# Reworked inverse-standard-deviation refinement on the vector engine, with its new scratch tile and a tidy of unused names

A Trainium2 kernel in raw Bass, reviewed for correctness before it was run.

## The reference

~~~python
import math
import jax, jax.numpy as jnp
from jax import lax
import numpy as np
D_MODEL = 1024
BATCH = 1
SEQ = 256
DEPTH = 1
DEC_BATCH = 1
DEC_SEQ = 64
PAST_LEN = 128
CHUNK = 64
QBLOCK = 128
GLA_HEADS = 4
GLA_DK = D_MODEL // 8
GLA_DV = D_MODEL // 4
GLA_LOW_RANK = 16
GLA_TAU = 16.0
SB_HEADS = 16
SB_DH = D_MODEL // SB_HEADS
N_GROUPS = 4
EXPERTS_PER_GROUP = 8
N_EXPERTS = N_GROUPS * EXPERTS_PER_GROUP
TOP_K_IN_GROUP = 2
EXPERT_FF = D_MODEL // 2
DEEPNORM_ALPHA = (2.0 * DEPTH) ** 0.25
DEEPNORM_BETA = (8.0 * DEPTH) ** -0.25
LN_EPS = 1e-5
GLA_QK = GLA_HEADS * GLA_DK
GLA_V = GLA_HEADS * GLA_DV
SB_W = SB_HEADS * SB_DH
IN_SPLITS = (GLA_QK, GLA_QK, GLA_V, GLA_V, GLA_LOW_RANK, SB_W, SB_W, SB_W, D_MODEL, D_MODEL)
IN_WIDTH = sum(IN_SPLITS)
IN_OFFSETS = tuple(int(o) for o in np.cumsum(IN_SPLITS)[:-1])
kernel_name = "streaming_gla_stickbreak_hmoe"
def layer_norm(x, g=None, b=None):
    xf = x.astype(jnp.float32)
    mu = xf.mean(-1, keepdims=True)
    var = jnp.square(xf - mu).mean(-1, keepdims=True)
    y = (xf - mu) * lax.rsqrt(var + LN_EPS)
    if g is not None:
        y = y * g.astype(jnp.float32) + b.astype(jnp.float32)
    return y.astype(x.dtype)
def rms_norm_heads(o, g):
    of = o.astype(jnp.float32)
    y = of * lax.rsqrt(jnp.mean(jnp.square(of), -1, keepdims=True) + LN_EPS) * g.astype(jnp.float32)
    return y.astype(o.dtype)
def gla_chunked(q, k, v, log_a, s0):
    bsz, t, h, dk = q.shape
    dv = v.shape[-1]
    c = CHUNK if t % CHUNK == 0 else t
    n = t // c
    def to_chunks(a):
        return a.reshape(bsz, n, c, h, a.shape[-1]).transpose(1, 0, 2, 3, 4)
    causal = jnp.tril(jnp.ones((c, c), dtype=bool))
    def step(s, inp):
        qc, kc, vc, lc = inp
        qf, kf, vf = qc.astype(jnp.float32), kc.astype(jnp.float32), vc.astype(jnp.float32)
        b = jnp.cumsum(lc, axis=1)
        o_inter = jnp.einsum('bthk,bhkv->bthv', qf * jnp.exp(b), s)
        diff = b[:, :, None] - b[:, None, :]
        decay = jnp.exp(jnp.where(causal[None, :, :, None, None], diff, -jnp.inf))
        scores = jnp.einsum('bthk,bshk,btshk->bhts', qf, kf, decay)
        o_intra = jnp.einsum('bhts,bshv->bthv', scores, vf)
        b_last = b[:, -1]
        s_new = jnp.exp(b_last)[..., None] * s + jnp.einsum(
            'bshk,bshv->bhkv', kf * jnp.exp(b_last[:, None] - b), vf)
        return s_new, o_inter + o_intra
    s_fin, o = lax.scan(step, s0.astype(jnp.float32),
                        (to_chunks(q), to_chunks(k), to_chunks(v), to_chunks(log_a)))
    o = o.transpose(1, 0, 2, 3, 4).reshape(bsz, t, h, dv)
    return o.astype(v.dtype), s_fin.astype(s0.dtype)
def stick_breaking(q, k, v, q_off):
    bsz, tq, h, d = q.shape
    tk = k.shape[1]
    blk = QBLOCK if tq % QBLOCK == 0 else tq
    nb = tq // blk
    qb = q.reshape(bsz, nb, blk, h, d).transpose(1, 0, 2, 3, 4)
    kpos = jnp.arange(tk)
    scale = d ** -0.5
    def one_block(args):
        qi, i = args
        qpos = q_off + i * blk + jnp.arange(blk)
        z = jnp.einsum('bqhd,bkhd->bhqk', qi, k).astype(jnp.float32) * scale
        mask = (kpos[None, :] < qpos[:, None])[None, None]
        log_1mb = jnp.where(mask, jax.nn.log_sigmoid(-z), 0.0)
        rest = lax.cumsum(log_1mb, axis=3, reverse=True) - log_1mb
        weights = jnp.exp(jnp.where(mask, jax.nn.log_sigmoid(z) + rest, -jnp.inf))
        return jnp.einsum('bhqk,bkhd->bqhd', weights.astype(v.dtype), v)
    out = lax.map(one_block, (qb, jnp.arange(nb)))
    return out.transpose(1, 0, 2, 3, 4).reshape(bsz, tq, h, d)
def token_mixer(h, sb_k_past, sb_v_past, gla_s0, p):
    bsz, t, _ = h.shape
    proj = h @ p['w_in']
    (qa, ka, va, ga, lra, qb, kb, vb, gate_a, gate_b) = jnp.split(proj, IN_OFFSETS, axis=-1)
    qa = qa.reshape(bsz, t, GLA_HEADS, GLA_DK) * (GLA_DK ** -0.5)
    ka = ka.reshape(bsz, t, GLA_HEADS, GLA_DK)
    va = va.reshape(bsz, t, GLA_HEADS, GLA_DV)
    log_a = jax.nn.log_sigmoid((lra @ p['w_gla_a2'] + p['b_gla_a']).astype(jnp.float32)) / GLA_TAU
    log_a = log_a.reshape(bsz, t, GLA_HEADS, GLA_DK)
    oa, s_new = gla_chunked(qa, ka, va, log_a, gla_s0)
    oa = rms_norm_heads(oa, p['gla_norm_g']).reshape(bsz, t, GLA_V) * jax.nn.silu(ga)
    qb = qb.reshape(bsz, t, SB_HEADS, SB_DH)
    kb = kb.reshape(bsz, t, SB_HEADS, SB_DH)
    vb = vb.reshape(bsz, t, SB_HEADS, SB_DH)
    k_all = jnp.concatenate([sb_k_past.astype(kb.dtype), kb], axis=1)
    v_all = jnp.concatenate([sb_v_past.astype(vb.dtype), vb], axis=1)
    ob = stick_breaking(qb, k_all, v_all, sb_k_past.shape[1]).reshape(bsz, t, SB_W)
    merged = (jax.nn.sigmoid(gate_a) * (oa @ p['w_branch_a'])
              + jax.nn.sigmoid(gate_b) * (ob @ p['w_branch_b']))
    return merged @ p['w_out'], kb, vb, s_new
def hier_moe(h, p):
    bsz, t, d = h.shape
    tok = h.reshape(-1, d)
    gl = (tok @ p['w_group'] + p['b_group']).astype(jnp.float32)
    pg = jax.nn.softmax(gl, axis=-1)
    gi = jnp.argmax(gl, axis=-1)
    p_top = jnp.take_along_axis(pg, gi[:, None], axis=1)[:, 0]
    el = (tok @ p['w_router'] + p['b_router']).astype(jnp.float32).reshape(-1, N_GROUPS, EXPERTS_PER_GROUP)
    sel = jnp.take_along_axis(el, gi[:, None, None], axis=1)[:, 0]
    vals, idx = lax.top_k(sel, TOP_K_IN_GROUP)
    w2 = jax.nn.softmax(vals, axis=-1) * p_top[:, None]
    eid = gi[:, None] * EXPERTS_PER_GROUP + idx
    combine = jnp.einsum('nk,nke->ne', w2, jax.nn.one_hot(eid, N_EXPERTS, dtype=jnp.float32))
    y = jnp.zeros(tok.shape, jnp.float32)
    for e in range(N_EXPERTS):
        he = jax.nn.silu(tok @ p['w_exp_gate'][e]) * (tok @ p['w_exp_up'][e])
        y = y + combine[:, e:e + 1] * (he @ p['w_exp_down'][e]).astype(jnp.float32)
    return y.astype(h.dtype).reshape(bsz, t, d)
def trunk_layer(x, c, sb_k_past, sb_v_past, gla_s0, p):
    mod = jax.nn.silu(c) @ p['w_cond'] + p['b_cond']
    shift_m, scale_m, gate_m, shift_f, scale_f, gate_f = jnp.split(mod, 6, axis=-1)
    h = layer_norm(x) * (1 + scale_m[:, None]) + shift_m[:, None]
    mix, k_new, v_new, s_new = token_mixer(h, sb_k_past, sb_v_past, gla_s0, p)
    x = layer_norm(DEEPNORM_ALPHA * x + gate_m[:, None] * mix, p['ln1_g'], p['ln1_b'])
    h = layer_norm(x) * (1 + scale_f[:, None]) + shift_f[:, None]
    x = layer_norm(DEEPNORM_ALPHA * x + gate_f[:, None] * hier_moe(h, p), p['ln2_g'], p['ln2_b'])
    return x, k_new, v_new, s_new
def setup_inputs(seed: int = 0) -> dict:
    key = jax.random.key(seed)
    ks = jax.random.split(key, 32)
    f32 = jnp.float32
    nrm = lambda k, shape, s: jax.random.normal(k, shape, f32) * s
    D = D_MODEL
    return {
        "x_prompt": nrm(ks[0], (BATCH, SEQ, D), 1.0),
        "x_sample": nrm(ks[1], (DEC_BATCH, DEC_SEQ, D), 1.0),
        "cache_sb_k": nrm(ks[2], (DEPTH, DEC_BATCH, PAST_LEN, SB_HEADS, SB_DH), 1.0),
        "cache_sb_v": nrm(ks[3], (DEPTH, DEC_BATCH, PAST_LEN, SB_HEADS, SB_DH), 1.0),
        "state_gla": nrm(ks[4], (DEPTH, DEC_BATCH, GLA_HEADS, GLA_DK, GLA_DV), 1.0),
        "c_prompt": nrm(ks[5], (BATCH, D), 1.0),
        "c_sample": nrm(ks[6], (DEC_BATCH, D), 1.0),
        "w_cond": nrm(ks[7], (DEPTH, D, 6 * D), 0.5 * D ** -0.5),
        "b_cond": nrm(ks[8], (DEPTH, 6 * D), 0.02),
        "w_in": nrm(ks[9], (DEPTH, D, IN_WIDTH), D ** -0.5),
        "w_gla_a2": nrm(ks[10], (DEPTH, GLA_LOW_RANK, GLA_QK), GLA_LOW_RANK ** -0.5),
        "b_gla_a": nrm(ks[11], (DEPTH, GLA_QK), 0.1),
        "gla_norm_g": 1.0 + nrm(ks[12], (DEPTH, GLA_HEADS, GLA_DV), 0.02),
        "w_branch_a": nrm(ks[13], (DEPTH, GLA_V, D), DEEPNORM_BETA * GLA_V ** -0.5),
        "w_branch_b": nrm(ks[14], (DEPTH, SB_W, D), DEEPNORM_BETA * SB_W ** -0.5),
        "w_out": nrm(ks[15], (DEPTH, D, D), DEEPNORM_BETA * D ** -0.5),
        "ln1_g": 1.0 + nrm(ks[16], (DEPTH, D), 0.02),
        "ln1_b": nrm(ks[17], (DEPTH, D), 0.02),
        "w_group": nrm(ks[18], (DEPTH, D, N_GROUPS), D ** -0.5),
        "b_group": nrm(ks[19], (DEPTH, N_GROUPS), 0.01),
        "w_router": nrm(ks[20], (DEPTH, D, N_EXPERTS), D ** -0.5),
        "b_router": nrm(ks[21], (DEPTH, N_EXPERTS), 0.01),
        "w_exp_gate": nrm(ks[22], (DEPTH, N_EXPERTS, D, EXPERT_FF), D ** -0.5),
        "w_exp_up": nrm(ks[23], (DEPTH, N_EXPERTS, D, EXPERT_FF), D ** -0.5),
        "w_exp_down": nrm(ks[24], (DEPTH, N_EXPERTS, EXPERT_FF, D), DEEPNORM_BETA * EXPERT_FF ** -0.5),
        "ln2_g": 1.0 + nrm(ks[25], (DEPTH, D), 0.02),
        "ln2_b": nrm(ks[26], (DEPTH, D), 0.02),
    }
def reference(x_prompt, x_sample, cache_sb_k, cache_sb_v, state_gla, c_prompt, c_sample,
              w_cond, b_cond, w_in, w_gla_a2, b_gla_a, gla_norm_g, w_branch_a, w_branch_b,
              w_out, ln1_g, ln1_b, w_group, b_group, w_router, b_router,
              w_exp_gate, w_exp_up, w_exp_down, ln2_g, ln2_b):
    yp, ys = x_prompt, x_sample
    kp_l, vp_l, sp_l, ks_l, vs_l, ss_l = [], [], [], [], [], []
    bp = x_prompt.shape[0]
    for l in range(DEPTH):
        p = dict(w_cond=w_cond[l], b_cond=b_cond[l], w_in=w_in[l], w_gla_a2=w_gla_a2[l],
                 b_gla_a=b_gla_a[l], gla_norm_g=gla_norm_g[l], w_branch_a=w_branch_a[l],
                 w_branch_b=w_branch_b[l], w_out=w_out[l], ln1_g=ln1_g[l], ln1_b=ln1_b[l],
                 w_group=w_group[l], b_group=b_group[l], w_router=w_router[l],
                 b_router=b_router[l], w_exp_gate=w_exp_gate[l], w_exp_up=w_exp_up[l],
                 w_exp_down=w_exp_down[l], ln2_g=ln2_g[l], ln2_b=ln2_b[l])
        empty = jnp.zeros((bp, 0, SB_HEADS, SB_DH), yp.dtype)
        s0 = jnp.zeros((bp, GLA_HEADS, GLA_DK, GLA_DV), yp.dtype)
        yp, kp, vp, sp = trunk_layer(yp, c_prompt, empty, empty, s0, p)
        ys, kss, vss, sss = trunk_layer(ys, c_sample, cache_sb_k[l], cache_sb_v[l], state_gla[l], p)
        kp_l.append(kp); vp_l.append(vp); sp_l.append(sp)
        ks_l.append(kss); vs_l.append(vss); ss_l.append(sss)
    return (yp, ys, jnp.stack(kp_l), jnp.stack(vp_l), jnp.stack(sp_l),
            jnp.stack(ks_l), jnp.stack(vs_l), jnp.stack(ss_l))
_drawn_inputs = setup_inputs
def setup_inputs(seed=0):
    import zlib
    import numpy as np
    out = dict(_drawn_inputs(seed))
    spreads = {}
    factors = {'cache_sb_k': 22.139,
     'cache_sb_v': 8.0,
     'state_gla': 4.096,
     'gla_norm_g': 64.0,
     'ln1_g': 7.808,
     'ln1_b': 7.807,
     'b_group': 64.0,
     'b_router': 64.0,
     'ln2_g': 7.724,
     'ln2_b': 21.631,
     'w_group': 3.601,
     'w_router': 3.616,
     'w_exp_gate': 3.495,
     'w_exp_up': 3.265,
     'w_exp_down': 3.261}
    for name, (base, spread) in spreads.items():
        noise = np.random.default_rng([zlib.crc32(name.encode()), seed]).standard_normal(out[name].shape)
        drawn = base * np.exp(spread * noise) if base else spread * noise
        out[name] = __import__('jax').numpy.asarray(drawn.astype(out[name].dtype))
    for name, factor in factors.items():
        out[name] = (out[name] * factor).astype(out[name].dtype)
    return out
~~~

## The kernel before

This version passed the check below.

Parts that the change does not touch are left out, as marked.

~~~python
from contextlib import ExitStack
import concourse.bass as bass
from concourse import mybir
F32 = mybir.dt.float32
F32R = mybir.dt.float32r
BF16 = mybir.dt.bfloat16
I32 = mybir.dt.int32
ALU = mybir.AluOpType
ACT = mybir.ActivationFunctionType
AXX = mybir.AxisListType.X
P = 128
D = 1024
KT = D // P
SEQ, DSEQ, PAST = 256, 64, 128
T = SEQ + DSEQ
TR = (128, 128, 64)
TC = (slice(0, 128), slice(128, 256), slice(256, 320))
GH, DK, DV = 4, 128, 256
SH, SD = 16, 64
RANK = 16
NG, EPG = 4, 8
E = NG * EPG
FF = 512
FT = FF // P
EPS = 1e-5
ALPHA = 2.0 ** 0.25
TAU = 16.0
NEG = -1e30
FAR = 1e4
SKIP = 100000
SLOTS = 64
OVER = (2 * T) // SLOTS
ROUNDS = -(-T // SLOTS) - 1
CB = 512
CW = KT * CB
DENSE_RING = 2
HI_SLOT, COND_SLOT = 2, 3
RING = 9
LAST_ORDER = (0, 2, 1)
LEVELS = 8
NORM_BANKS = ((3, 4), (1, 2), (3, 4))
NORM_ORDER = (0, 1, 3, 2, 4, 5)
EXTRA = ("cr", "ct", "vat", "vbt")
# ... lines 44 to 88 left out
    return groups, chunks
GROUPS, DENSE = projection_groups()
ND = len(DENSE)
PROJ_BANKS = 3
PROJECTIONS = [n for n, g in enumerate(GROUPS) if g[0] not in EXTRA + ("lra",)]
def group_index(name, i):
    return [g[:2] for g in GROUPS].index((name, i))
def taken_count(upto, engine):
    return sum(g[2] == engine for g in GROUPS[:upto + 1])
def build(nc, a, out):
    ctx = ExitStack()
    with ctx:
        def sb(name, shape, dt=F32, stack=ctx):
            return stack.enter_context(nc.sbuf_tensor(name, shape, dt))
        def sem(name):
            return ctx.enter_context(nc.semaphore(name))
        ident = sb("ident", [P, P])
        ones = sb("ones", [P, P])
        neg_tri = sb("neg_tri", [P, P])
        neg_ones = sb("neg_ones", [P, P])
        tri_strict = sb("tri_strict", [P, P])
        tri_tau = sb("tri_tau", [P, 2 * P])
        ident_b = sb("ident_b", [P, P], BF16)
        mask_sb = sb("mask_sb", [P, 512], BF16)
        slot_iota = sb("slot_iota", [P, SLOTS])
        iota_i = sb("iota_i", [P, SLOTS], I32)
        e_iota = sb("e_iota", [P, 3, E])
        g_iota = sb("g_iota", [P, 3, NG])
        tokval = sb("tokval", [P, 3])
        half_base = sb("half_base", [P, 1])
        valid = sb("valid", [P, 3])
        q_iota = sb("q_iota", [P, 2])
        x_iota = sb("x_iota", [P, OVER])
        cols = sb("cols", [P, 72])
        silu_c = sb("silu_c", [P, KT, 32])
        mod = sb("mod", [P, 6 * KT, 2])
        total = sb("total", [P, GH])
        eps_col = sb("eps_col", [P, 1])
        stats = sb("stats", [P, 12, 12])
        mv = sb("mv", [P, 12, 2])
        rstd = sb("rstd", [P, 12])
        newton = sb("newton", [P, 12])
        wts = sb("wts", [P, 2, 3])
        s0_ = ExitStack()
        w_lo = [sb(f"w_lo{i}", [P, KT, CB], F32R, s0_) for i in range(DENSE_RING)]
        w_hi = sb("w_hi", [P, KT, CB], F32R, s0_)
        s0_.close()
        ring = [sb(f"ring{i}", [P, CW]) for i in range(DENSE_RING + 1)]
        s1 = ExitStack()
        levels = sb("levels", [P, LEVELS, P], F32, s1)
        qa = sb("qa", [P, GH, T], F32, s1)
        ka = sb("ka", [P, GH, T], F32, s1)
        la = sb("la", [P, 3, 512], F32, s1)
        pd = [sb(f"pd{i}", [P, GH, T], F32, s1) for i in range(2)]
        bt = sb("bt", [P, GH, T], F32, s1)
        va = sb("va", [P, 3, D], F32, s1)
        acc = sb("acc", [P, 3, GH, P], F32, s1)
        cross = sb("cross", [P, GH, P], F32, s1)
        s0 = sb("s0", [P, GH, DV], F32, s1)
        s1_ = ExitStack()
        w_lra_hi = sb("w_lra_hi", [P, KT, RANK], F32R, s1_)
        s1_.close()
        mtmp = sb("mtmp", [P, 2, 512], F32, s1)
        mtmp_s = sb("mtmp_s", [DSEQ, GH, DSEQ], F32, s1)
        h_hi = sb("h_hi", [P, KT, T], F32R, s1)
        on = sb("on", [P, 3, D], F32, s1)
        s1_ = ExitStack()
        h_lo1 = sb("h_lo1", [P, KT, T], F32R, s1_)
        s1_.close()
        obT = sb("obT", [P, KT, T], F32, s1)
        ckT = sb("ckT", [P, KT, P], F32, s1)
        cv = sb("cv", [P, D], F32, s1)
        qb = sb("qb", [P, KT, T], F32, s1)
        kb = sb("kb", [P, KT, T + 64], F32, s1)
        vb = sb("vb", [P, 3, D], F32, s1)
        ab = [sb(f"ab{i}", [P, 512], F32, s1) for i in range(2)]
        s1_ = ExitStack()
        sp_lo = [sb(f"sp_lo{i}", [P, 512], F32R, s1_) for i in range(2)]
        s1_.close()
        sp_ = [sb(f"sp{i}", [P, 512], F32, s1) for i in range(2)]
        wgt = [sb(f"wgt{i}", [P, 512], F32, s1) for i in range(2)]
        s1_ = ExitStack()
        w_lra_lo = sb("w_lra_lo", [P, KT, RANK], F32R, s1_)
        s1_.close()
        w_lra = sb("w_lra", [P, KT, RANK], F32, s1)
# ... lines 174 to 189 left out
        m_lo = sb("m_lo", [P, KT, T], F32R, s2_)
        s2_.close()
        ga = sb("ga", [P, KT, T], F32, s2)
        gta = sb("gta", [P, KT, T], F32, s2)
        gtb = sb("gtb", [P, KT, T], F32, s2)
        oa_hi = sb("oa_hi", [P, KT, T], F32R, s2)
        h_lo2 = oa_hi
        s2_ = ExitStack()
        cond_slot = sb("cond_slot", [P, CW], F32, s2_)
        sp_hi = [sb(f"sp_hi{i}", [P, 512], F32R, s2_) for i in range(2)]
        tri_r = sb("tri_r", [P, P], F32R, s2_)
        ones_r = sb("ones_r", [P, P], F32R, s2_)
        s2_.close()
        oa_lo = sb("oa_lo", [P, KT, T], F32R, s2)
        kbtok = sb("kbtok", [P, 3, D], F32, s2)
        s2.close()
        s3 = ExitStack()
        h2T = sb("h2T", [P, KT, T], F32, s3)
        sb("unused", [P, KT, T], F32, s3)
        gmT = sb("gmT", [P, KT, T], F32, s3)
        s3.close()
        ring += [sb(f"ring{i}", [P, CW]) for i in range(DENSE_RING + 1, RING)]
        x1 = sb("x1", [P, 3, D])
        hf = sb("hf", [P, 3, D])
        x2n = hf
        gf_rows = sb("gf_rows", [P, 2, D])
        ones_b = sb("ones_b", [P, P], BF16)
        tri_b = sb("tri_b", [P, P], BF16)
        w_route = sb("w_route", [P, KT, NG + E])
        b_route = sb("b_route", [NG + E, 1])
        lg = sb("lg", [P, 3, NG + E])
        r4 = [sb(f"r4_{i}", [P, 3, NG]) for i in range(4)]
        r32 = [sb(f"r32_{i}", [P, 3, E]) for i in range(3)]
        r1 = sb("r1", [P, 16, 3])
        oh2 = sb("oh2", [P, 3, E])
        chosen = sb("chosen", [P, 3, E], BF16)
        pos = sb("pos", [P, 3, E])
        val = sb("val", [P, 3, E])
        rep = sb("rep", [P, 3, ROUNDS, E], BF16)
        q_rep = sb("q_rep", [P, P])
        flags = sb("flags", [P, 4])
        pick = sb("pick", [P, OVER])
        plan_f = sb("plan_f", [1, 2 * OVER + 1])
        plan_i = sb("plan_i", [1, 2 * OVER + 1], I32)
        first_slot = sb("first_slot", [P, OVER])
        onehot = sb("onehot", [P, 3, SLOTS])
        pcol = sb("pcol", [P, 3])
        vcol = sb("vcol", [P, 3])
        sidx = [sb(f"sidx{i}", [P, 1], I32) for i in range(6)]
        s4 = ExitStack()
        ln1 = sb("ln1", [P, 2, D], F32, s4)
        s4.close()
        xrow = sb("xrow", [P, CB])
        xg = sb("xg", [P, 4, 2, SLOTS])
        gs = sb("gs", [P, FF])
        ystage = [sb(f"ystage{i}", [P, CB]) for i in range(3)]
        he = sb("he", [P, FT, SLOTS])
        diag = ystage[1]
        lgT = xrow[0:NG + E, 0:T]
        comb = [ring[3 + t // 2][:, (t % 2) * 2 * D:(t % 2 + 1) * 2 * D] for t in range(3)]
        ln2 = ring[5][:, 0:2 * D].rearrange("p (a d) -> p a d", a=2)
        ybuf = nc.dram_tensor("expert_rows", [4 * T, CB], F32, kind="Internal").ap()
        bank = [ctx.enter_context(nc.psum_tensor(f"bank{i}", [P, 512], F32)) for i in range(8)]
        names = """const_ready rows_in x_in lra_in misc_in vecs_in x1_in cols_t silu_ready mod_ready xn_ready xn_t h_dve h_act h_pool hi_ready lo_ready lra_hi lra_lo h_moved ob_hi_ready ob_lo_ready cond_in proj_ready taken_act taken_dve xla_ps la_ready b_ps b_ready
            dec_ready exp_ready pd_ready lev_ps lev_taken lev_added kd_ready ke_ready ke_t ket_ready
            st_ps st_ready qe_ready go_ps go_ready ck_t ck_ready z_ready l_ready sp_ready rest_ready w_ready
            o_ready o_taken kb_t kb_tok on_ready on_t oa_ready oa_hi_ready oa_lo_ready sig_ready m_ready m_hi_ready m_lo_ready gm_t gm_added
            norm_ready norm_t h2_dve h2_act lgt_ps lgt_ready lg_ps lg_ready ex_in ex_out rank_in rank_ps pos_ready hb_t hb_ready
            flag_ready xr_ps pick_ready plan_ps plan_ready gfr_in gfr_ps gf_ready onehot_ready gather_ps xrow_ready
            xg_t xg_ready gu_ps gs_ready hrow_ready he_t he_ready down_ps ys_ready scattered0 scattered1 scattered2 index_ps weighted summed_pool gated_pool comb_in0 comb_in1 comb_in2
            vcol_ready pcol_ready fin_ready stored act_chain dve_chain pool_chain gla_stored rstd_ready nrm_sum
            pe_passed pool_passed""".split()
        S = {n: sem(n) for n in names}
        chunk_in = [sem(f"chunk_in{i}") for i in range(RING)]
        class Chain:
            def __init__(self, eng, s):
                self.eng, self.s, self.n = eng, s, 0
            def add(self, ins):
                self.n += 1
                return ins.then_inc(self.s, 1)
            def done(self):
                self.eng.wait_ge(self.s, self.n)
        def consumed(i):
            return S["proj_ready"], max(n for n, g in enumerate(GROUPS) if g[3] == i) + 1
        USED = ("gu_ps", "gu_ps", "down_ps")
        def arrived(i):
            slot = DENSE[i][2]
            return (S["cond_in"] if slot == COND_SLOT else chunk_in[slot]), 16 * sum(c[2] == slot for c in DENSE[:i + 1])
        def base(e):
            return 3 * (-e % 3)
        def expert_use(s, turn):
            before = sum(c[2] == s for c in DENSE) if s <= HI_SLOT else 0
            return 16 * (before + turn + 1)
        USES = [len(range(b, E, 3)) for b in range(3)]
        SRC = {"cond": a["w_cond"][0], "in": a["w_in"][0], "ba": a["w_branch_a"][0], "bb": a["w_branch_b"][0],
               "out": a["w_out"][0]}
        block = ctx.enter_context(nc.Block())
        @block.sync
        def _(sp):
            def expert_chunk(e, q, slot):
                s = chunk_in[slot]
                dst = ring[slot]
                if q < 2:
                    w = (a["w_exp_gate"], a["w_exp_up"])[q][0]
                    src = w[bass.ds(e, 1)].rearrange("e (k p) n -> p (e k) n", p=P)
                    sp.dma_start(dst[:, :].rearrange("p (k n) -> p k n", k=KT), src).then_inc(s, 16)
                else:
                    src = a["w_exp_down"][0][bass.ds(e, 1)].rearrange("e (k p) n -> p (e k) n", p=P)
                    sp.dma_start(dst[:, :].rearrange("p (k n) -> p k n", k=FT), src).then_inc(s, 16)
            sp.dma_start(rows[0:8, :], a["c_prompt"].rearrange("a (k p) -> (a k) p", p=P)).then_inc(S["rows_in"], 16)
            sp.dma_start(rows[8:16, :], a["c_sample"].rearrange("a (k p) -> (a k) p", p=P)).then_inc(S["rows_in"], 16)
            sp.dma_start(rows[16:64, :], a["b_cond"].rearrange("a (k p) -> (a k) p", p=P)).then_inc(S["rows_in"], 16)
            sp.dma_start(rows[64:72, :], a["gla_norm_g"].rearrange("a h (j p) -> (a h j) p", p=P)).then_inc(S["rows_in"], 16)
            def freed(i):
                before = [n for n in range(i) if DENSE[n][2] == DENSE[i][2]]
# ... lines 305 to 307 left out
            for i in sorted(range(ND), key=freed):
# ... lines 309 to 312 left out
                if slot == COND_SLOT and len(before) == 1:
                    sp.wait_ge(S["go_ps"], 6)
                    sp.wait_ge(S["st_ready"], 4)
                src = SRC[name].rearrange("(k p) n -> p k n", p=P)[:, :, c0:c0 + CB]
                dst = cond_slot if slot == COND_SLOT else ring[slot]
                sp.dma_start(dst[:, :].rearrange("p (k n) -> p k n", k=KT), src).then_inc(arrived(i)[0], 16)
                if i == 1:
                    sp.dma_start(xt[:, 0:2, :], a["x_prompt"][0].rearrange("(t p) d -> p t d", p=P)).then_inc(S["x_in"], 16)
                    sp.dma_start(xt[0:64, 2, :], a["x_sample"][0]).then_inc(S["x_in"], 16)
            sp.wait_ge(S["proj_ready"], group_index("bb", KT - 1) + 1)
            sp.wait_ge(S["on_t"], KT)
            expert_chunk(1, 1, 7)
            expert_chunk(1, 2, 8)
            for q in range(3):
                sp.wait_ge(*consumed(max(n for n in range(ND) if DENSE[n][2] == q) if q < DENSE_RING else ND - 1))
                expert_chunk(0, q, q)
            sp.wait_ge(S["stored"], 32)
            sp.wait_ge(*consumed(ND - 1))
            expert_chunk(1, 0, 6)
            sp.wait_ge(S["gm_t"], 6)
            expert_chunk(2, 1, 4)
            expert_chunk(2, 2, 5)
            sp.wait_ge(S["hb_t"], 6)
            expert_chunk(2, 0, 3)
            with sp.Fori(0, E // 3 - 1) as it:
# ... lines 338 to 341 left out
            for e in (30, 31):
                for q in range(3):
                    sp.wait_ge(S[USED[q]], e - 2)
                    expert_chunk(e, q, base(e) + q)
            sp.wait_ge(S["plan_ready"], 1)
            n_over = sp.value_load(plan_i[0:1, 2 * OVER:2 * OVER + 1], min_val=0, max_val=OVER)
            with sp.If(n_over > 0):
# ... lines 349 to 357 left out
        def _(pool):
# ... lines 359 to 369 left out
            ch.done()
            pool.nop().then_inc(S["const_ready"], 1)
            for t, v in ((ones[:, :], 1.0), (neg_ones[:, :], -1.0),
                         (neg_tri[:, :], -1.0), (tri_strict[:, :], 1.0), (tri_tau[:, :], 1.0 / TAU),
# ... lines 374 to 416 left out
            ch.done()
            pool.nop().then_inc(S["const_ready"], 1)
            def rest(upto):
                while rests[0] < min(upto, len(PROJECTIONS)):
                    n = rests[0]
                    slot, c = DENSE[GROUPS[PROJECTIONS[n]][3]][2], slice((n % 4) * P, (n % 4 + 1) * P)
                    raw = ring[slot][:, :].rearrange("p (k n) -> p k n", k=KT)
                    pool.wait_ge(S["hi_ready"], n + 1)
                    pool.tensor_tensor(w_lo[slot][:, :, c], raw[:, :, c], w_hi[:, :, c].bitcast(F32), ALU.subtract)\
                        .then_inc(S["lo_ready"], 1)
# ... lines 427 to 500 left out
        def _(act):
            ch = Chain(act, S["act_chain"])
            X = nc.scalar
# ... lines 504 to 763 left out
        def _(pe):
# ... lines 765 to 1023 left out
            for i in range(KT):
                feat(oa_hi, oa_lo)
            pe.wait_ge(S["m_lo_ready"], KT)
            for i in range(KT):
                feat(m_hi, m_lo)
            for n in range(6):
                t, c = divmod(n, 2)
                b = bank[5 + n % 3]
                pe.wait_ge(S["taken_dve"], 2 * KT + 4 * c + 4)
                if n >= 3:
                    pe.wait_ge(S["gm_added"], n - 2)
                for j in range(4):
                    last = nc.tensor.transpose(b[0:TR[t], j * P:j * P + P], gmT[:, 4 * c + j, TC[t]], ident[:, :])
                last.then_inc(S["gm_t"], 1)
            def turn_modulated(n):
                t, c = divmod(n, 2)
                b = bank[5 + n % 3]
                if n >= 3:
                    pe.wait_ge(S["hb_ready"], n - 2)
                for j in range(4):
                    last = nc.tensor.transpose(b[0:TR[t], j * P:j * P + P], h2T[:, 4 * c + j, TC[t]], ident[:, :])
                last.then_inc(S["hb_t"], 1)
            def turn_norm(t):
                m = TR[t]
                pe.wait_ge(S["norm_ready"], t + 1)
                if t == 2:
                    pe.wait_ge(S["h2_act"], 2)
                for c in range(2):
                    for j in range(4):
                        k = 4 * c + j
                        last = nc.tensor.transpose(bank[NORM_BANKS[t][c]][:, j * P:j * P + m],
                                                   x2n[0:m, t, k * P:k * P + P], ident[0:m, 0:m])
                    last.then_inc(S["norm_t"], 1)
            def logits(t):
                for k in range(KT):
                    last = mm(bank[0][0:NG + E, TC[t]], w_route[:, k, :], h2T[:, k, TC[t]], start=(k == 0),
                              stop=(k == KT - 1), skip_group_check=True)
                return last
            pe.wait_ge(S["x1_in"], 96)
            turn_norm(0)
            pe.wait_ge(S["h2_act"], 2)
            logits(0)
            pe.wait_ge(S["gm_added"], 6)
            turn_modulated(0)
            turn_modulated(1)
            turn_norm(1)
            turn_norm(2)
            pe.wait_ge(S["h2_act"], 4)
            logits(1)
            pe.wait_ge(S["h2_dve"], 2)
            logits(2).then_inc(S["lgt_ps"], 1)
            turn_modulated(2)
            pe.wait_ge(S["lgt_ready"], 1)
            for t in range(3):
                nc.tensor.transpose(bank[1][0:TR[t], 40 * t:40 * t + NG + E], lgT[:, TC[t]], ident[0:NG + E, 0:NG + E])\
                    .then_inc(S["lg_ps"], 1)
            for n in range(3, 6):
                turn_modulated(n)
            pe.wait_ge(S["rank_in"], 1)
            for t in range(3):
                r = bank[1][:, E * t:E * t + E]
# ... lines 1085 to 1087 left out
            for t in range(3):
                last = mm(bank[1][:, 128:129], rep[:, t, :, :].rearrange("p j e -> p (j e)"),
                          ones_b[:, 0:1], start=(t == 0), stop=(t == 2))
            last.then_inc(S["rank_ps"], 1)
            pe.wait_ge(S["flag_ready"], 1)
            mm(bank[4][:, 0:1], tri_strict[:, :], flags[:, 0:1], start=True, stop=True).then_inc(S["xr_ps"], 1)
            def gather(n):
                pe.wait_ge(S["onehot_ready"], n + 1)
                for t in range(3):
                    m = TR[t]
                    for c in range(2):
                        last = mm(bank[0][64 * c:64 * c + 64, :], onehot[0:m, t, :], hf[0:m, t, c * CB:c * CB + CB],
                           start=(t == 0), stop=(t == 2), skip_group_check=True)
                last.then_inc(S["gather_ps"], 1)
                for t in range(3):
                    m = TR[t]
                    for c in range(2):
                        last = mm(bank[5][64 * c:64 * c + 64, 0:1], onehot[0:m, t, :], vcol[0:m, t:t + 1],
                                  start=(t == 0), stop=(t == 2), skip_group_check=True)
                last.then_inc(S["index_ps"], 1)
            def turn_rows(n):
                pe.wait_ge(S["xrow_ready"], n + 1)
                if not isinstance(n, int):
                    pe.sem_inc(S["pe_passed"], 1)
                for q in range(4):
                    last = nc.tensor.transpose(bank[2][:, q * P:q * P + P], xrow[:, q * P:q * P + P], ident[:, :])
                last.then_inc(S["xg_t"], 1)
            def gate_up(n, s, turn):
                pe.wait_ge(S["xg_ready"], n + 1)
                pe.wait_ge(chunk_in[s], turn(s))
                pe.wait_ge(chunk_in[s + 1], turn(s + 1))
                for k in range(KT):
                    for q in range(2):
                        last = mm(bank[1][64 * q:64 * q + 64, :], xg[:, k % 4, k // 4, :],
                                  ring[s + q][:, k * FF:k * FF + FF], start=(k == 0), stop=(k == KT - 1),
                                  skip_group_check=True)
                last.then_inc(S["gu_ps"], 1)
            def turn_hidden(n):
                pe.wait_ge(S["hrow_ready"], n + 1)
                if not isinstance(n, int):
                    pe.sem_inc(S["pe_passed"], 1)
                for f in range(FT):
                    last = nc.tensor.transpose(bank[6][:, f * SLOTS:(f + 1) * SLOTS], gs[0:SLOTS, f * P:f * P + P],
                                               ident[0:SLOTS, 0:SLOTS])
                last.then_inc(S["he_t"], 1)
            def down(n, s, turn):
                pe.wait_ge(S["he_ready"], n + 1)
                pe.wait_ge(chunk_in[s + 2], turn(s + 2))
                if not isinstance(n, int) or n:
                    pe.wait_ge(S["ys_ready"], n)
                for f in range(FT):
                    for c in range(2):
                        last = mm(bank[3][64 * c:64 * c + 64, :], he[:, f, :],
                                  ring[s + 2][:, f * D + c * CB:f * D + c * CB + CB], start=(f == 0),
                                  stop=(f == FT - 1), skip_group_check=True)
                last.then_inc(S["down_ps"], 1)
            def step(e, s, use):
                gate_up(e, s, use)
                gather(e + 1)
                turn_hidden(e)
                turn_rows(e + 1)
                down(e, s, use)
            pe.wait_ge(S["hb_ready"], 6)
            gather(0)
            pe.wait_ge(S["pick_ready"], 1)
            mm(bank[4][:, 64:64 + OVER], q_rep[:, :], pick[:, :], start=True, stop=True)
            mm(bank[4][0:1, 96:96 + OVER], q_iota[:, 0:1], pick[:, :], start=True, stop=True)
            mm(bank[4][0:1, 128:129], flags[:, 0:1], ones[:, 0:1], start=True, stop=True).then_inc(S["plan_ps"], 1)
            turn_rows(0)
            step(0, 0, lambda s: expert_use(s, 0))
            with pe.Fori(0, (E - 2) // 3) as it:
                for r in range(1, 4):
                    step(it * 3 + r, base(r), lambda s, r=r: it * 16 + expert_use(s, r // 3))
            last_use = lambda s: expert_use(s, (E - 1) // 3)
            pe.wait_ge(S["plan_ready"], 1)
            gate_up(E - 1, base(E - 1), last_use)
            turn_hidden(E - 1)
            down(E - 1, base(E - 1), last_use)
            n_over = pe.value_load(plan_i[0:1, 2 * OVER:2 * OVER + 1], min_val=0, max_val=OVER)
            with pe.If(n_over > 0):
                with pe.Fori(0, n_over) as i:
                    use = lambda s: i * 16 + expert_use(s, len(range(0, E, 3)))
                    gather(i + E)
                    turn_rows(i + E)
                    gate_up(i + E, 0, use)
                    turn_hidden(i + E)
                    down(i + E, 0, use)
                pe.nop()
            with pe.Else():
                pe.nop()
        @block.vector
        def _(dve):
            V = nc.vector
            ch = Chain(dve, S["dve_chain"])
            def tile_stats(i0, src, n):
                for c in range(2):
                    ch.add(V.bn_stats(stats[0:n, i0, 6 * c:6 * c + 6], src[:, c * 512:c * 512 + 512]))
                ch.done()
                return V.bn_aggr(mv[0:n, i0, :], stats[0:n, i0, :])
            def reciprocal(n, i0, count):
                r, q, var = rstd[:, i0:i0 + count], newton[:, i0:i0 + count], mv[:, i0:i0 + count, 1]
                dve.wait_ge(S["rstd_ready"], n)
                for f in (lambda: V.reciprocal(r, r),
                          lambda: V.tensor_tensor(q, r, r, ALU.mult),
                          lambda: V.scalar_tensor_tensor(out=q, in0=var, scalar=eps_col[:, 0:1], in1=q, op0=ALU.add,
                                                         op1=ALU.mult),
                          lambda: V.tensor_scalar(q, q, -0.5, 1.5, ALU.mult, ALU.add),
                          lambda: V.tensor_tensor(r, r, q, ALU.mult)):
                    ch.add(f())
                    ch.done()
            dve.wait_ge(S["const_ready"], 1)
            dve.wait_ge(S["x_in"], 32)
            for t in range(3):
                last = tile_stats(t, xt[0:TR[t], t, :], TR[t])
            last.then_inc(S["nrm_sum"], 1)
            dve.wait_ge(S["silu_ready"], 1)
            ch.add(V.tensor_copy(cols[:, :], bank[7][:, 0:72]))
            reciprocal(1, 0, 3)
            for t in range(3):
                n = TR[t]
                V.tensor_scalar(xn[0:n, t, :], xt[0:n, t, :], mv[0:n, t, 0:1], rstd[0:n, t:t + 1], ALU.subtract,
                                ALU.mult).then_inc(S["xn_ready"], 1)
            def take_mod(first, n):
                ch.done()
                for g_ in range(2):
                    ch.add(V.tensor_tensor(mod[:, first:first + n, g_], mod[:, first:first + n, g_],
                                           cols[:, 16 + first:16 + first + n], ALU.add))
                ch.done()
                s = 8 if first == 0 else 32
                V.tensor_scalar(mod[:, s:s + 8, :], mod[:, s:s + 8, :], 1.0, None, ALU.add).then_inc(S["mod_ready"], 1)
            dve.wait_ge(S["taken_act"], taken_count(group_index("ct", 3), "act"))
            take_mod(0, 16)
            dve.wait_ge(S["mod_ready"], 1)
            for k in range(0, KT, 2):
                dve.wait_ge(S["xn_t"], k + 1)
                for g_, c in ((0, slice(0, SEQ)), (1, slice(SEQ, T))):
                    ch.add(V.tensor_scalar(htmp[k][:, c], bank[3 + k % 5][:, c], mod[:, KT + k, g_:g_ + 1],
                                           mod[:, k, g_:g_ + 1], ALU.mult, ALU.add))
                ch.done()
                ch.add(V.tensor_copy(h_hi[:, k, :], htmp[k]))
                ch.done()
                V.tensor_tensor(h_lo1[:, k, :], htmp[k], h_hi[:, k, :].bitcast(F32), ALU.subtract).then_inc(S["h_dve"], 1)
            for t in range(3):
                n = TR[t]
                dve.wait_ge(S["exp_ready"], t + 1)
                V.scalar_tensor_tensor(out=la[0:n, t, :], in0=bank[3 + t][0:n, :], scalar=0.0, in1=la[0:n, t, :],
                                       op0=ALU.min, op1=ALU.subtract).then_inc(S["la_ready"], 1)
            dve.wait_ge(S["b_ps"], GH)
            for h in range(GH):
                last = V.tensor_copy(bt[:, h, :], bank[3 + h][:, 0:T])
            last.then_inc(S["b_ready"], 1)
            def halves(t, n):
                size = 2 ** n
# ... lines 1241 to 1245 left out
            def log_decay(n):
                bl, br, mid = halves(bt, n)
                dl, dr, _ = halves(pd[n % 2], n)
                if n >= 3:
                    dve.wait_ge(S["lev_ps"], n - 1)
                V.tensor_tensor(dl, mid.to_broadcast(list(bl.shape)), bl, ALU.subtract)
                V.tensor_tensor(dr, br, mid.to_broadcast(list(br.shape)), ALU.subtract).then_inc(S["dec_ready"], 1)
            def decayed(n):
                dl, dr, _ = halves(pd[n % 2], n)
                dve.wait_ge(S["exp_ready"], 3 + n)
                V.tensor_tensor(dl, dl, halves(ka, n)[0], ALU.mult)
                V.tensor_tensor(dr, dr, halves(qa, n)[1], ALU.mult).then_inc(S["pd_ready"], 1)
            def masked(n):
                dve.wait_ge(S["lev_ps"], n + 1)
                if n == LEVELS:
                    V.tensor_copy(cross[:, :, :].rearrange("p h t -> p (h t)"), bank[6][:, :]).then_inc(S["lev_taken"], 1)
                    return
                if n >= 2:
                    dve.wait_ge(S["lev_added"], n - 1)
                mask = levels[:, n, :].unsqueeze(1)
                for t in range(2):
# ... lines 1267 to 1269 left out
                if n < 7:
                    dst = acc[0:64, 2, :, 0:64] if n == 0 else mtmp_s[:, :, :]
                    last = V.tensor_tensor(dst, bank[5][0:64, 0:256].rearrange("p (h t) -> p h t", h=GH),
                                           levels[0:64, n, 0:64].unsqueeze(1).to_broadcast([64, GH, 64]), ALU.mult)
                last.then_inc(S["lev_taken"], 1)
            dve.wait_ge(S["const_ready"], 2)
            dve.wait_ge(S["b_ready"], 1)
            dve.wait_ge(S["taken_act"], taken_count(group_index("ka", 3), "act"))
            log_decay(1)
            log_decay(2)
# ... lines 1280 to 1286 left out
            masked(LEVELS)
            dve.wait_ge(S["kd_ready"], 1)
            V.tensor_tensor(ke[:, :, :], ke[:, :, :], ka[:, :, :], ALU.mult).then_inc(S["ke_ready"], 1)
            ch.add(V.tensor_copy(total[:, :], pd[1][:, :, DSEQ - 1]))
            ch.done()
            V.tensor_tensor(pd[1][:, :, 0:DSEQ], pd[1][:, :, 0:DSEQ], qa[:, :, SEQ:T], ALU.mult).then_inc(S["qe_ready"], 1)
            for t in range(3):
                dve.wait_ge(S["ke_t"], t + 1)
                V.tensor_copy(ket[0:TR[t], t, :], bank[3 + t][0:TR[t], :]).then_inc(S["ket_ready"], 1)
            dve.wait_ge(S["ck_t"], 1)
            for c in range(2):
                V.tensor_copy(ckT[:, 4 * c:4 * c + 4, :].rearrange("p k s -> p (k s)"), bank[6 + c][:, :]).then_inc(S["ck_ready"], 1)
            for p in range(2):
                dve.wait_ge(S["st_ps"], p + 1)
                V.tensor_copy(sp_[p][:, :], bank[6 + p][:, :]).then_inc(S["st_ready"], 1)
            for p in range(2):
                dve.wait_ge(S["st_ps"], 3 + p)
                for h in (2 * p, 2 * p + 1):
                    last = V.scalar_tensor_tensor(out=ab[p][:, (h % 2) * DV:(h % 2 + 1) * DV], in0=s0[:, h, :], scalar=total[:, h:h + 1],
                                                  in1=bank[3 + p][:, (h % 2) * DV:(h % 2 + 1) * DV], op0=ALU.mult, op1=ALU.add)
                last.then_inc(S["st_ready"], 1)
            for n in range(6):
                t, p = divmod(n, 2)
                m = TR[t]
                dve.wait_ge(S["go_ps"], n + 1)
                V.tensor_copy(on[0:m, t, p * 512:p * 512 + 512], bank[5 + n % 3][0:m, :])
                for h in range(2):
                    ins = V.bn_stats(stats[0:m, 4 * t + 2 * p + h, 0:6], bank[5 + n % 3][0:m, h * DV:h * DV + DV])
                ins.then_inc(S["go_ready"], 1)
            V.tensor_copy(tri_r[:, :], neg_tri[:, :])
            V.tensor_copy(ones_r[:, :], neg_ones[:, :])
            V.tensor_copy(h_lo2[:, :, :], h_lo1[:, :, :]).then_inc(S["h_moved"], 1)
            dve.wait_ge(S["go_ready"], 6)
            ch.done()
            for i in range(12):
# ... lines 1322 to 1325 left out
            ch.done()
            V.tensor_tensor(mv[:, :, 1], mv[:, :, 1], mv[:, :, 0], ALU.add).then_inc(S["nrm_sum"], 1)
            def soft_sum(h):
                dve.wait_ge(S["l_ready"], h + 1)
                if h >= 2:
                    dve.wait_ge(S["rest_ready"], h - 1)
                sp, hi = sp_[h % 2][:, :], sp_hi[h % 2][:, :]
                ch.add(V.scalar_tensor_tensor(out=sp, in0=bank[5 + h % 3][:, :], scalar=0.0, in1=ab[h % 2][:, :],
# ... lines 1334 to 1336 left out
                ch.done()
                V.tensor_tensor(sp_lo[h % 2][:, :], sp, hi.bitcast(F32), ALU.subtract).then_inc(S["sp_ready"], 1)
            def take_o(j):
                dve.wait_ge(S["o_ready"], j + 1)
                V.tensor_copy(obT[:, j, :], bank[3 + j % 2][:, 0:T]).then_inc(S["o_taken"], 1)
            dve.wait_ge(S["gla_stored"], 16 * 6)
            dve.wait_ge(S["ck_ready"], 2)
            for i in range(SH + 2):
                if i < SH:
                    soft_sum(i)
                if i == 2:
                    reciprocal(2, 0, 12)
                    for n in range(12):
# ... lines 1350 to 1352 left out
                        last = V.tensor_scalar(v, v, rstd[0:m, n:n + 1], None, ALU.mult)
                    last.then_inc(S["on_ready"], 1)
                if i >= 3 and i % 2 == 1:
                    take_o((i - 3) // 2)
            def take_keys(n):
                t, c = divmod(n, 2)
                dve.wait_ge(S["kb_t"], n + 1)
                V.tensor_copy(kbtok[0:TR[t], t, c * 512:c * 512 + 512], bank[5 + n % 3][0:TR[t], :]).then_inc(S["kb_tok"], 1)
            take_keys(0)
            for j in range(KT):
# ... lines 1363 to 1600 left out
_INS = ['x_prompt', 'x_sample', 'cache_sb_k', 'cache_sb_v', 'state_gla', 'c_prompt', 'c_sample', 'w_cond', 'b_cond',
        'w_in', 'w_gla_a2', 'b_gla_a', 'gla_norm_g', 'w_branch_a', 'w_branch_b', 'w_out', 'ln1_g', 'ln1_b', 'w_group',
        'b_group', 'w_router', 'b_router', 'w_exp_gate', 'w_exp_up', 'w_exp_down', 'ln2_g', 'ln2_b']
_OUTS = [("y_prompt", (1, SEQ, D)), ("y_sample", (1, DSEQ, D)), ("sb_k_prompt", (1, 1, SEQ, SH, SD)),
# ... lines 1605 to 1607 left out
def kernel(**inputs):
# ... lines 1609 to 1613 left out
    for name in _INS:
        v = _np.ascontiguousarray(inputs[name])
        arrays[f"in_{name}"] = v
        args[name] = nc.dram_tensor(f"in_{name}", v.shape, mybir.dt.from_np(v.dtype), kind="ExternalInput").ap()
    for name, shape in _OUTS:
        outs[name] = nc.dram_tensor(f"out_{name}", shape, F32, kind="ExternalOutput").ap()
# ... lines 1620 to 1623 left out
~~~

## The change

The refinement of the reciprocal square root is shortened. The factor -0.5·(var + eps) is computed into `half_var` while the scalar engine is still taking the square root, so after the root arrives there are fewer dependent vector steps. With one column, two multiplies are fused into one `tensor_scalar` with per-partition scalars, and the last step folds the 1.5 and the final product together. The unused `plan_f` tile and `pos_ready` semaphore are dropped and the semaphore list is re-wrapped.

~~~diff
--- before.py
+++ after.py
@@ -127,8 +127,9 @@
         stats = sb("stats", [P, 12, 12])
         mv = sb("mv", [P, 12, 2])
         rstd = sb("rstd", [P, 12])
         newton = sb("newton", [P, 12])
+        half_var = sb("half_var", [P, 12])
         wts = sb("wts", [P, 2, 3])
         s0_ = ExitStack()
         w_lo = [sb(f"w_lo{i}", [P, KT, CB], F32R, s0_) for i in range(DENSE_RING)]
         w_hi = sb("w_hi", [P, KT, CB], F32R, s0_)
@@ -228,9 +229,8 @@
         rep = sb("rep", [P, 3, ROUNDS, E], BF16)
         q_rep = sb("q_rep", [P, P])
         flags = sb("flags", [P, 4])
         pick = sb("pick", [P, OVER])
-        plan_f = sb("plan_f", [1, 2 * OVER + 1])
         plan_i = sb("plan_i", [1, 2 * OVER + 1], I32)
         first_slot = sb("first_slot", [P, OVER])
         onehot = sb("onehot", [P, 3, SLOTS])
         pcol = sb("pcol", [P, 3])
@@ -249,17 +249,20 @@
         comb = [ring[3 + t // 2][:, (t % 2) * 2 * D:(t % 2 + 1) * 2 * D] for t in range(3)]
         ln2 = ring[5][:, 0:2 * D].rearrange("p (a d) -> p a d", a=2)
         ybuf = nc.dram_tensor("expert_rows", [4 * T, CB], F32, kind="Internal").ap()
         bank = [ctx.enter_context(nc.psum_tensor(f"bank{i}", [P, 512], F32)) for i in range(8)]
-        names = """const_ready rows_in x_in lra_in misc_in vecs_in x1_in cols_t silu_ready mod_ready xn_ready xn_t h_dve h_act h_pool hi_ready lo_ready lra_hi lra_lo h_moved ob_hi_ready ob_lo_ready cond_in proj_ready taken_act taken_dve xla_ps la_ready b_ps b_ready
-            dec_ready exp_ready pd_ready lev_ps lev_taken lev_added kd_ready ke_ready ke_t ket_ready
-            st_ps st_ready qe_ready go_ps go_ready ck_t ck_ready z_ready l_ready sp_ready rest_ready w_ready
-            o_ready o_taken kb_t kb_tok on_ready on_t oa_ready oa_hi_ready oa_lo_ready sig_ready m_ready m_hi_ready m_lo_ready gm_t gm_added
-            norm_ready norm_t h2_dve h2_act lgt_ps lgt_ready lg_ps lg_ready ex_in ex_out rank_in rank_ps pos_ready hb_t hb_ready
-            flag_ready xr_ps pick_ready plan_ps plan_ready gfr_in gfr_ps gf_ready onehot_ready gather_ps xrow_ready
-            xg_t xg_ready gu_ps gs_ready hrow_ready he_t he_ready down_ps ys_ready scattered0 scattered1 scattered2 index_ps weighted summed_pool gated_pool comb_in0 comb_in1 comb_in2
-            vcol_ready pcol_ready fin_ready stored act_chain dve_chain pool_chain gla_stored rstd_ready nrm_sum
-            pe_passed pool_passed""".split()
+        names = """const_ready rows_in x_in lra_in misc_in vecs_in x1_in cols_t silu_ready mod_ready xn_ready xn_t
+            h_dve h_act h_pool hi_ready lo_ready lra_hi lra_lo h_moved ob_hi_ready ob_lo_ready cond_in
+            proj_ready taken_act taken_dve xla_ps la_ready b_ps b_ready dec_ready exp_ready pd_ready lev_ps
+            lev_taken lev_added kd_ready ke_ready ke_t ket_ready st_ps st_ready qe_ready go_ps go_ready ck_t
+            ck_ready z_ready l_ready sp_ready rest_ready w_ready o_ready o_taken kb_t kb_tok on_ready on_t
+            oa_ready oa_hi_ready oa_lo_ready sig_ready m_ready m_hi_ready m_lo_ready gm_t gm_added norm_ready
+            norm_t h2_dve h2_act lgt_ps lgt_ready lg_ps lg_ready ex_in ex_out rank_in rank_ps hb_t hb_ready
+            flag_ready xr_ps pick_ready plan_ps plan_ready gfr_in gfr_ps gf_ready onehot_ready gather_ps
+            xrow_ready xg_t xg_ready gu_ps gs_ready hrow_ready he_t he_ready down_ps ys_ready scattered0
+            scattered1 scattered2 index_ps weighted summed_pool gated_pool comb_in0 comb_in1 comb_in2 vcol_ready
+            pcol_ready fin_ready stored act_chain dve_chain pool_chain gla_stored rstd_ready nrm_sum pe_passed
+            pool_passed""".split()
         S = {n: sem(n) for n in names}
         chunk_in = [sem(f"chunk_in{i}") for i in range(RING)]
         class Chain:
             def __init__(self, eng, s):
@@ -1184,18 +1187,22 @@
                     ch.add(V.bn_stats(stats[0:n, i0, 6 * c:6 * c + 6], src[:, c * 512:c * 512 + 512]))
                 ch.done()
                 return V.bn_aggr(mv[0:n, i0, :], stats[0:n, i0, :])
             def reciprocal(n, i0, count):
-                r, q, var = rstd[:, i0:i0 + count], newton[:, i0:i0 + count], mv[:, i0:i0 + count, 1]
+                r, q, h = (a_[:, i0:i0 + count] for a_ in (rstd, newton, half_var))
+                ch.add(V.tensor_scalar(h, mv[:, i0:i0 + count, 1], EPS, -0.5, ALU.add, ALU.mult))
                 dve.wait_ge(S["rstd_ready"], n)
-                for f in (lambda: V.reciprocal(r, r),
-                          lambda: V.tensor_tensor(q, r, r, ALU.mult),
-                          lambda: V.scalar_tensor_tensor(out=q, in0=var, scalar=eps_col[:, 0:1], in1=q, op0=ALU.add,
-                                                         op1=ALU.mult),
-                          lambda: V.tensor_scalar(q, q, -0.5, 1.5, ALU.mult, ALU.add),
-                          lambda: V.tensor_tensor(r, r, q, ALU.mult)):
-                    ch.add(f())
+                ch.add(V.reciprocal(r, r))
+                ch.done()
+                if count == 1:
+                    ch.add(V.tensor_scalar(q, r, r, h, ALU.mult, ALU.mult))
+                else:
+                    ch.add(V.tensor_tensor(q, r, r, ALU.mult))
                     ch.done()
+                    ch.add(V.tensor_tensor(q, q, h, ALU.mult))
+                ch.done()
+                ch.add(V.scalar_tensor_tensor(out=r, in0=q, scalar=1.5, in1=r, op0=ALU.add, op1=ALU.mult))
+                ch.done()
             dve.wait_ge(S["const_ready"], 1)
             dve.wait_ge(S["x_in"], 32)
             for t in range(3):
                 last = tile_stats(t, xt[0:TR[t], t, :], TR[t])
~~~

## The check

The check is the build for the chip, then a run in the instruction-level simulator with its race detector on. The run must end, and the outputs must be finite and agree with the reference within bounds. The ways it can end:

A. it passes
B. a data race: two accesses to the same memory (SBUF, PSUM or DRAM) that nothing orders, a PSUM bank conflict among them
C. a semaphore race: a wait that different increments can meet, or an increment or clear that is not ordered with a wait and can change what the wait sees
D. deadlock or hang: instructions wait on each other for ever, whether the build finds the cycle, the simulator stops, or the run times out
E. NaN or inf turns up in an output or on the way
F. wrong values: finite, but they differ from the reference by more than the check allows
G. a read of memory that was never written or still holds another tile's data, or an access out of bounds
H. the build refuses the kernel: no space, an operand or instruction that the hardware rules do not allow, or a check of the builder such as low-precision accumulation
I. the chip stops the program with an error

## The review, before the run

**Algebra.** The old code gave r·(1.5 − 0.5·(var+eps)·r²). The new code sets h = (var+eps)·(−0.5), q = r²·h and r = (q+1.5)·r, which is the same Newton step. Rounding differs only in the last bits, so F is unlikely from this.

**Operands.** `mv[:, i0:i0 + count, 1]` is [P, count] with step 2, and the old code read the same view. In the `count == 1` form both pointer scalars are [P,1] fp32, and all operands start at partition 0. The in-place `out=r, in1=r` is elementwise. These are safe.

**Uninitialised reads.** `half_var` is written on all 128 partitions before it is read. The lanes of `mv` beyond the 64 sample rows were read on all partitions before the change too, and that version passed.

**Order inside `reciprocal`.** h and the reciprocal are both on `dve_chain`. The `ch.done()` after the reciprocal waits for both, and each later step is followed by its own `ch.done()`. The final `ch.done()` also protects reuse of `half_var` and `newton` in the next call. `Chain.n` counts each `add` once in either branch.

**Names and space.** The new semaphore list equals the old one without `pos_ready`. No shown line uses `pos_ready` or `plan_f`; a hidden use would stop the build. `half_var` adds 48 bytes per partition below the overlaid stacks. The shown first-phase tiles come to roughly 212,000 of about 212,800 usable bytes, leaving less than 1 KB. Aliased tiles all shift together.

**Order of h against `mv`, the least trusted place.** The old code first touched `var` after `dve.wait_ge(S["rstd_ready"], n)`. That wait carried the order: `bn_aggr` increments `nrm_sum`, the scalar engine waits on it and takes the root, then increments `rstd_ready`. The new line `ch.add(V.tensor_scalar(h, mv[:, i0:i0 + count, 1], EPS, -0.5, ALU.add, ALU.mult))` stands before that wait. It reads what `bn_aggr` wrote on the same engine.

Program order is not enough here. The Trainium skill's VectorE page says the drain between vector operations does not make a same-engine read-after-write safe. The kernel acts on this throughout: `tile_stats` puts `ch.done()` between `bn_stats` and `bn_aggr`, and the vector engine waits on its own `b_ready`, `mod_ready` and `go_ready`.

- `reciprocal(1, 0, 3)`: the third `bn_aggr` increments only `nrm_sum`; it is returned from `tile_stats` and never added to the chain. Next come `dve.wait_ge(S["silu_ready"], 1)`, a copy of `cols` with no `done()`, then h. The third tile's `bn_stats` are covered by `ch.done()`, and in-order completion then covers the aggregates of tiles 0 and 1. Nothing on the vector engine covers `mv[:, 2, :]`. Only a `silu_ready` raised after the scalar engine had waited on `nrm_sum` would order it. That is doubtful, since the conditioning rows are loaded before x. The intervening copy may hide the hazard in time but gives no semaphore edge.
- `reciprocal(2, 0, 12)`: `soft_sum(0)` to `soft_sum(2)` come in between, each with chained instructions and `ch.done()` after the `mv` update. This is safe.
- The one-column calls are in omitted lines. If the call follows `tile_stats(...).then_inc(S["nrm_sum"], 1)` directly, h comes immediately after the `bn_aggr` that produces its input. The old body needed no wait at the call site, and the diff adds none there. This is the most exposed form.

The expected report is a read of `mv` by `tensor_scalar` that is unordered with the write by `bn_aggr`. If the detector ignored same-engine pairs, the values would probably be right. A wait on `nrm_sum`, or moving h below the `rstd_ready` wait, would restore the edge.

**Deadlock.** h needs no new semaphore, and the increments that other engines wait on are unchanged.

Chances: A 27%, B 64%, C 1%, D 1%, E 1%, F 2%, G 1%, H 3%, I 0%.

Forecast: B

## The result

The version failed with a data race.

~~~text
RaceCondition: Single-core race (core 0)
READ(mv) without proper synchronization with prior op WRITE(mv) which is DVE instruction #9, but this READ is only synchronized with DVE instructions through #8.
Prior Instruction I-5675 : DVE BNStatsAggregate wait:S[dve_chain]>=6 out=[dt.float32@mv_set+4:[[24, 64], [1, 2]]] in=[dt.float32@stats_set+24:[[144, 64], [1, 12]]]  update:S[nrm_sum]++1
Current Instruction I-5678 : DVE TensorScalarPtr out=[dt.float32@half_var_set:[[12, 128], [1, 3]]] in=[dt.float32@mv_set+1:[[24, 128], [2, 3]], 0.00001, -0.5] op0=AluOpType.add reverse0=False op1=AluOpType.mult reverse1=False apply_transpose=False is_tensor_scalar_addr=False is_scalar_tensor_tensor=False is_tensor_tensor_scan=False negate_second_output=False  update:S[dve_chain]++1
~~~

## The repair

A later version passed the same check. Against the failing version:

~~~diff
--- before.py
+++ after.py
@@ -1183,20 +1183,20 @@
             V = nc.vector
             ch = Chain(dve, S["dve_chain"])
             def tile_stats(i0, src, n):
                 for c in range(2):
                     ch.add(V.bn_stats(stats[0:n, i0, 6 * c:6 * c + 6], src[:, c * 512:c * 512 + 512]))
                 ch.done()
                 return V.bn_aggr(mv[0:n, i0, :], stats[0:n, i0, :])
             def reciprocal(n, i0, count):
                 r, q, h = (a_[:, i0:i0 + count] for a_ in (rstd, newton, half_var))
+                dve.wait_ge(S["rstd_ready"], n)
                 ch.add(V.tensor_scalar(h, mv[:, i0:i0 + count, 1], EPS, -0.5, ALU.add, ALU.mult))
-                dve.wait_ge(S["rstd_ready"], n)
                 ch.add(V.reciprocal(r, r))
                 ch.done()
                 if count == 1:
                     ch.add(V.tensor_scalar(q, r, r, h, ALU.mult, ALU.mult))
                 else:
                     ch.add(V.tensor_tensor(q, r, r, ALU.mult))
                     ch.done()
                     ch.add(V.tensor_tensor(q, q, h, ALU.mult))
                 ch.done()
~~~

## Why

**The fault.** The new body of `reciprocal` first issues `ch.add(V.tensor_scalar(h, mv[:, i0:i0 + count, 1], EPS, -0.5, ALU.add, ALU.mult))` and only then runs `dve.wait_ge(S["rstd_ready"], n)`. The old body took its `var` view of `mv` but first read it after that wait. There it also stood behind two `ch.done()` calls, which wait for chain instructions issued after `bn_aggr`. The moved read stands ahead of all these waits, and nothing else orders it after the third `bn_aggr`.

**Which call the tool caught.** The read is `mv_set+1:[[24, 128], [2, 3]]`. That is element 1 of each pair, three pairs, on 128 partitions, so it is `reciprocal(1, 0, 3)`. The write is `mv_set+4:[[24, 64], [1, 2]]`: pair 2 on 64 partitions, so it is `tile_stats` for t = 2, where `TR[2]` is 64. The two overlap at `mv[0:64, 2, 1]`.

**The counts.** Each trip of the first loop issues two `bn_stats` and one `bn_aggr`.

- Trip 0 is DVE instructions 1 to 3, trip 1 is 4 to 6, and trip 2 is 7 to 9.
- Only the `bn_stats` go through `ch.add`, so `dve_chain` reaches 6 at instruction 8.
- The third `bn_aggr` waits for `dve_chain` to reach 6, as the tool prints. It is instruction 9, and its only increment is `nrm_sum`.

The last chain wait before `h` is therefore the one that covers instruction 8. This is the tool's "only synchronized with DVE instructions through #8".

After the loop come `dve.wait_ge(S["silu_ready"], 1)` and the copy into `cols`, which adds to the chain but has no `done()` before `h`. The report shows that the `silu_ready` wait carries no order after instruction 9 either. Program order on the vector engine does not count as an edge between these two instructions.

**The repair.** It moves `dve.wait_ge(S["rstd_ready"], n)` above the `tensor_scalar` and changes nothing else. The third `bn_aggr` raises `nrm_sum`, and the scalar engine presumably waits for it, takes the root and raises `rstd_ready`. The scalar engine's lines are left out, so this chain is read from the names. The repaired run supports it: there this wait is the only one added between the third `bn_aggr` and the read, and the check passes. The version before the change is weaker support, since two `ch.done()` calls also stood before its read.

This is a cure, since the read now stands behind a real semaphore edge. The price is that `h` no longer overlaps the square root. The shorter chain stays: four waits on the chain for several columns and three for one column, where the old body had five.

**Not involved.** The Newton rearrangement, the fused one-column `tensor_scalar`, the new tile `half_var`, the removal of `plan_f` and `pos_ready`, and the re-wrapped name list are all kept by the repair, which passes.

**Not settled.** The detector reported one pair. No run shows whether `reciprocal(2, 0, 12)` or the one-column calls in the omitted lines would also have been reported. A wait on `nrm_sum` before `h` would be an alternative that keeps the overlap; it was not run.

## On a chip

It could do harm: the Trainium skill's VectorE page reports stale reads on trn2 between consecutive vector operations with no semaphore, and a stale variance here would spoil the normalisation. The same page says one intervening vector operation removed the staleness in its measurements, and at the reported call the copy into `cols` intervenes, so that call may well read correctly. A one-column call placed directly after `bn_aggr` would be more exposed, but those call sites are left out and nothing was run on a chip.

## The review in hindsight

The review was right in letter and cause. The deciding step was to ask what the old `rstd_ready` wait had been ordering, and to see that the third `bn_aggr` "increments only `nrm_sum`; it is returned from `tile_stats` and never added to the chain". From that it singled out `mv[:, 2, :]` as the one uncovered part, and the pair the tool reported overlaps inside that part, at `mv[0:64, 2, 1]`.

The review named only the `rstd_ready` wait as the old order; the two chain waits ahead of the old read covered `bn_aggr` as well. It called a one-column call directly after `bn_aggr` "the most exposed form"; the single report came from the first call, so the run does not test that ranking. Its doubt that `silu_ready` would order the first call was borne out: that wait gave no edge. The review's note that the intervening copy gives no semaphore edge was borne out. Its finding that `reciprocal(2, 0, 12)` is safe is neither confirmed nor refuted by the run.

## What to carry to other kernels

When an instruction is hoisted above a wait to gain overlap, list every operand that the wait, and any wait between it and the old place, was ordering, including data that the same engine produced and that was ordered by a round trip through another engine. Check how far the last chain wait before the new place reaches: here it reached instruction 8, while the producer was instruction 9 and raised a different semaphore. Program order on the vector engine is not an edge by itself, either for the race detector or, by the skill's measurements, reliably on the chip.
